# A change to a kernel

A Trainium2 kernel in raw Bass. Each change is traced through the code before it is run; then its result is given, and at the end why.

## The inputs

From the reference program:

~~~python
D_MODEL = 1024
BATCH = 1
SEQ = 512
DEPTH = 2
RET_HEADS = 4
RET_QK_DIM = 128
RET_V_DIM = 256
RET_QK_W = RET_HEADS * RET_QK_DIM
RET_V_W = RET_HEADS * RET_V_DIM
RET_CHUNK = 128
ROPE_BASE = 10000.0
POOL_WINDOWS = (2, 4, 8, 16)
POOL_GROUPS = 4
POOL_GROUP_DIM = D_MODEL // 8
POOL_W = POOL_GROUPS * POOL_GROUP_DIM
N_BRANCH = 2
IN_W = 2 * RET_QK_W + 2 * RET_V_W + POOL_W + N_BRANCH * D_MODEL
IN_SPLITS = (RET_QK_W, 2 * RET_QK_W, 2 * RET_QK_W + RET_V_W, 2 * RET_QK_W + 2 * RET_V_W,
             2 * RET_QK_W + 2 * RET_V_W + POOL_W, 2 * RET_QK_W + 2 * RET_V_W + POOL_W + D_MODEL)
N_EXPERTS = 16
N_GROUPS = 4
EXPERTS_PER_GROUP = N_EXPERTS // N_GROUPS
TOP_K = 2
D_EXPERT = D_MODEL // 2
MOE_BLOCK = 256
EPS = 1e-6
kernel_name = "hybrid_retention_pool_grouped_moe_adaln"
_drawn_inputs = setup_inputs
def setup_inputs(seed: int = 0) -> dict:
    key = jax.random.key(seed)
    ks = jax.random.split(key, 20)
    f32 = jnp.float32
    nrm = lambda k, shape, sc: jax.random.normal(k, shape, f32) * sc
    return {
        "x": nrm(ks[0], (BATCH, SEQ, D_MODEL), 1.0),
        "c": nrm(ks[1], (BATCH, D_MODEL), 1.0),
        "w_ada": nrm(ks[2], (DEPTH, D_MODEL, 6 * D_MODEL), 0.5 * D_MODEL ** -0.5),
        "b_ada": nrm(ks[3], (DEPTH, 6 * D_MODEL), 0.02),
        "norm1_g": 1.0 + nrm(ks[4], (DEPTH, D_MODEL), 0.02),
        "norm2_g": 1.0 + nrm(ks[5], (DEPTH, D_MODEL), 0.02),
        "w_in": nrm(ks[6], (DEPTH, D_MODEL, IN_W), D_MODEL ** -0.5),
        "w_ret_o": nrm(ks[7], (DEPTH, RET_V_W, D_MODEL), RET_V_W ** -0.5),
        "pool_w": nrm(ks[8], (DEPTH, POOL_GROUPS, POOL_GROUP_DIM, POOL_GROUP_DIM), POOL_GROUP_DIM ** -0.5),
        "pool_scale": 1.0 + nrm(ks[9], (DEPTH, POOL_W), 0.1),
        "w_pool_o": nrm(ks[10], (DEPTH, POOL_W, D_MODEL), POOL_W ** -0.5),
        "w_out": nrm(ks[11], (DEPTH, D_MODEL, D_MODEL), D_MODEL ** -0.5),
        "w_router": nrm(ks[12], (D_MODEL, N_EXPERTS), D_MODEL ** -0.5),
        "b_router": nrm(ks[13], (N_EXPERTS,), 0.01),
        "w_e_gate": nrm(ks[14], (DEPTH, N_EXPERTS, D_MODEL, D_EXPERT), D_MODEL ** -0.5),
        "w_e_up": nrm(ks[15], (DEPTH, N_EXPERTS, D_MODEL, D_EXPERT), D_MODEL ** -0.5),
        "w_e_down": nrm(ks[16], (DEPTH, N_EXPERTS, D_EXPERT, D_MODEL), D_EXPERT ** -0.5),
        "final_g": 1.0 + nrm(ks[17], (D_MODEL,), 0.02),
    }
def setup_inputs(seed=0):
    import zlib
    import numpy as np
    out = dict(_drawn_inputs(seed))
    spreads = {}
    factors = {}
    for name, (base, spread) in spreads.items():
        noise = np.random.default_rng([zlib.crc32(name.encode()), seed]).standard_normal(out[name].shape)
        drawn = base * np.exp(spread * noise) if base else spread * noise
        out[name] = __import__('jax').numpy.asarray(drawn.astype(out[name].dtype))
    for name, factor in factors.items():
        out[name] = (out[name] * factor).astype(out[name].dtype)
    return out
~~~

## The kernel

This version passes the check below. Parts that the changes do not touch are left out, as marked.

~~~python
from contextlib import ExitStack
import numpy as np
import concourse.bass as bass
from concourse import mybir
F32 = mybir.dt.float32
F32R = mybir.dt.float32r
I32 = mybir.dt.int32
ALU = mybir.AluOpType
ACT = mybir.ActivationFunctionType
AX = mybir.AxisListType.X
P = 128
D = 1024
T = 512
DEPTH = 2
NT = T // P
# ... lines 16 to 37 left out
ADA_PIECES = 4
RAW_SLOTS = 8
W_SLOTS = 4
PRE = 4 * ADA_PIECES
RAW_MIX = MIX + NADA * ADA_PIECES
# ... lines 43 to 49 left out
ADA_GROUPS = [g for g, (name, n) in enumerate(GROUPS) if n == ADA_PIECES and name[0] not in "qO"]
# ... lines 51 to 76 left out
UNIT_LIST = [("h1", 8), ("q", 4), ("k", 4), ("y", 8), ("pw", 4), ("h2", 8)]
UNITS = dict(UNIT_LIST)
UNIT0 = {name: sum(n for _, n in UNIT_LIST[:i]) for i, (name, _) in enumerate(UNIT_LIST)}
NUNIT = sum(UNITS.values())
SPLIT_LIST = [u for u in UNIT_LIST if u[0] not in ("q", "k", "h2")]
# ... lines 82 to 86 left out
SPLIT0 = {name: sum(n for _, n in SPLIT_LIST[:i]) for i, (name, _) in enumerate(SPLIT_LIST)}
NSPLIT = sum(n for _, n in SPLIT_LIST)
CONST_WIDTH = [("ident", P), ("causal", P), ("before", P), ("ones", P), ("iota", P), ("early", 64),
               ("xi", 4), ("vscale", 4), ("slotid", 8), ("rev16", 16), ("rev4", 4),
               ("ecap", 16), ("blockid", NOV), ("eid", 16), ("eps", 1), ("wr", 8 * NE), ("br", NE),
               ("fold", NE)]
CONST_AT = {}
# ... lines 94 to 111 left out
def constants():
# ... lines 113 to 117 left out
    put("ident", np.eye(P))
    put("causal", (i[None, :] >= i[:, None]))
    put("before", (i[:, None] < i[None, :]))
    put("ones", np.ones((P, P)))
# ... lines 122 to 133 left out
    put("eps", np.full((P, 1), EPS))
    put("fold", i[:, None] % 32 == np.arange(NE)[None, :])
# ... lines 136 to 140 left out
    both = np.stack([np.concatenate([cos, cos], 1), np.concatenate([-sin, sin], 1)])
    return np.ascontiguousarray(both.reshape(2, NT, P, DK).transpose(2, 0, 1, 3).astype(np.float32))
def build(nc, w, x_in, c_in, consts, rotary, ada_rows, pool_w, pool_scale, final_g, out):
# ... lines 144 to 149 left out
    with ExitStack() as ctx:
        def sem(name):
            return ctx.enter_context(nc.semaphore(name))
# ... lines 153 to 162 left out
        hT_hi = sb("hT_hi", [P, 8, T], F32R, region(16))
        hT_lo = sb("hT_lo", [P, 8, T], F32R, region(16))
# ... lines 165 to 169 left out
        A = region(32)
# ... lines 171 to 186 left out
        scaled = sb("scaled", [P, 8, T], F32, A)
# ... lines 188 to 212 left out
        first_part = sb("first_part", [P, 512], F32, Dr + 5120)
        first_rows = sb("first_rows", [32, P], F32, Dr + 7168)
        first_turned = sb("first_turned", [P, 4, 2, 4], F32, Dr + 7680)
        first_cols = sb("first_cols", [P, 4, 4], F32, Dr + 7808)
# ... lines 217 to 229 left out
        ada_acc = sb("ada_acc", [P, 2, 512], F32, region(4))
# ... lines 231 to 235 left out
        before_r = sb("before_r", [P, P], F32R, const_at + 4 * CONST_AT["before"][0])
# ... lines 237 to 250 left out
        cond_raw = small("cond_raw", 8)
        ones_r = small("ones_r", P, F32R)
# ... lines 253 to 296 left out
        spare = small("spare", 1)
# ... lines 298 to 302 left out
        def k(name):
            o, n = CONST_AT[name]
            return const[:, o:o + n]
        ps = ctx.enter_context(nc.psum_tensor("ps", [P, 8, 512], F32))
        ident = k("ident")
# ... lines 308 to 315 left out
        unit_hi = sem("unit_hi")
        unit_free = sem("unit_free")
        x_landed = [sem(f"x_landed{t}") for t in range(NT)]
        first_rows_landed = sem("first_rows_landed")
        first_w_landed = [sem(f"first_w_landed{q}") for q in range(FIRST_W)]
        cond_ready = sem("cond_ready")
        first_used = sem("first_used")
        left_landed = [sem(f"left_landed{j}") for j in range(ADA_PIECES)]
        column_used = sem("column_used")
        column_summed = sem("column_summed")
# ... lines 326 to 331 stand in the diff
        first_sum = sem("first_sum")
        c_landed = sem("c_landed")
        ada_add_clear = sem("ada_add_clear")
        consts_landed = sem("consts_landed")
        cond_sig = sem("cond_sig")
        x_std_ready = sem("x_std_ready")
        h_ready = sem("h_ready")
        rot_done = sem("rot_done")
# ... lines 340 to 420 left out
        def unit_value(l, name, n):
            return l * NUNIT + (UNIT0[name] + n + 1)
# ... lines 423 to 434 left out
        def _(sp):
# ... lines 436 to 445 left out
            def column_half_load(a, j, part, semaphore):
                cols = slice(256 * part, 256 * part + 256)
                sp.dma_start(raw[:, j].rearrange("p (i n) -> p i n", i=2)[:, :, cols],
                             w[bass.ds(ADA_PIECES * a + j, 1)].rearrange("o p (i n) -> (o p) i n", i=2)[:, :, cols]
                             ).then_inc(semaphore, 16)
# ... lines 451 to 453 left out
            def x_load(t):
                sp.dma_start(x[:, t], x_in[:, t * D:(t + 1) * D]).then_inc(x_landed[t], 16)
# ... lines 456 to 458 left out
                sp.wait_ge(w_used, w_done(l, MIX + RING_TO - 7))
                for t in range(2):
                    sp.dma_start(pair_early[t][:], y_tiles[t]).then_inc(pair_in[t], 16)
                sp.dma_start(pair_2[:], y_tiles[2]).then_inc(pair_in[2], 16)
                for j in range(2):
                    sp.dma_start(pair_3[j][:], y_tiles[3][:, j]).then_inc(pair_in[3], 16)
            def first_q_load(j):
# ... lines 466 to 476 stand in the diff
                column_half_load(2, j, 1, landed[j])
            first_w_load(1)
            for j in range(ADA_PIECES):
                first_load(ADA_PIECES * 3 + j, ADA_PIECES + j)
            first_w_load(2)
            first_w_load(3)
            sp.wait_ge(first_used, 2)
            for j in range(ADA_PIECES):
# ... lines 485 to 487 left out
            for j in range(ADA_PIECES):
                sp.wait_ge(column_used, j + 1)
                first_load(ADA_PIECES + j, j)
            first_q_load(2)
            first_q_load(3)
            sp.wait_ge(column_used, 2 * ADA_PIECES)
# ... lines 494 to 532 left out
            r = e * EXP + n
            return ahead[:, r - RAW_SLOTS] if RAW_SLOTS <= r < RAW_SLOTS + AHEAD else raw[:, r % RAW_SLOTS]
        def stream_piece(l, q, r):
            return first_w[:, q] if l == 0 and q < FIRST_W else raw[:, r % RAW_SLOTS]
        @block.scalar
        def _(act):
            act.sem_inc(state_ready, 3)
            act.dma_start(cond_raw[:], c_in).then_inc(c_landed, 16)
# ... lines 541 to 550 stand in the diff
                else:
                    act.wait_ge(landed[r % RAW_SLOTS], land_value(l, r))
                act.wait_ge(w_used, l * PROD + (q + 1))
                act.activation(w_hi[:, q % W_SLOTS], stream_piece(l, q, r), ACT.Copy).then_inc(w_hi_ready, 1)
            def early_high(l, q):
                r = RAW_OF_W[q]
                act.wait_ge(landed[r % RAW_SLOTS], land_value(l, r))
                act.wait_ge(w_used, l * PROD + (q + 1) - W_SLOTS - 2)
                act.activation(w_hi[:, q % W_SLOTS], raw[:, r % RAW_SLOTS], ACT.Copy).then_inc(early_hi, 1)
            def row_deviations(t):
                act.activation(squares[:], x[:, t], ACT.Square, accum_out=x_ss[:, t:t + 1])
                act.drain()
                act.activation(x_std[:, t:t + 1], x_ss[:, t:t + 1], ACT.Sqrt, bias=k("eps"),
                               scale=1.0 / D).then_inc(x_std_ready, 1)
            def first_half_squares(t):
                act.activation(squares[:, 0:512], x[:, t, 0:512], ACT.Square, accum_out=x_ss0[:, t:t + 1])
                act.drain()
                act.activation(x_ms0[:, t:t + 1], x_ss0[:, t:t + 1], ACT.Identity, bias=k("eps"), scale=1.0 / D)
# ... lines 569 to 572 left out
            def full_deviation(t):
                act.activation(x_std[:, t:t + 1], x_ss[:, t:t + 1], ACT.Sqrt, bias=x_ms0[:, t:t + 1],
                               scale=1.0 / D).then_inc(x_std_ready, 1)
            def x_copy(l, t, halves=(0, 1)):
                for j in halves:
                    n = 2 * t + j
                    act.wait_ge(unit_ready, unit_value(l, "h2", n))
                    act.activation(hT[:, 4 * j:4 * j + 4, t * P:(t + 1) * P],
                                   ps[:, 4 + (UNIT0["h2"] + n) % 2].rearrange("p (a b) -> p a b", a=4),
                                   ACT.Copy).then_inc(unit_free, 1)
            def last_parts_copy(l):
                act.wait_ge(parts_ready, l * 2 + 2)
                act.activation(lg_parts[:, 3 * P:T], ps[:, 1, 0:P], ACT.Copy).then_inc(parts_copied, 1)
            def unit_hi_half(l, name, n, dst, scale=1.0):
                act.wait_ge(unit_ready, unit_value(l, name, n))
                bank = 4 + (UNIT0[name] + n) % 2
                act.activation(dst, ps[:, bank].rearrange("p (a b) -> p a b", a=4) if len(dst.shape) == 3 else ps[:, bank],
                               ACT.Copy, scale=scale).then_inc(unit_hi, 1)
            def norm_hi(l, name, t):
                for j in range(2):
                    unit_hi_half(l, name, 2 * t + j, hT_hi[:, 4 * j:4 * j + 4, t * P:(t + 1) * P])
            def retention_head(l, h):
                for n in range(3):
                    i = 3 * h + n
                    act.wait_ge(kv_used, l * 12 + (i + 1 + 2))
                    act.activation(state[:, n], kv_sum[:, n], ACT.Copy, scale=GAMMA_C[h]).then_inc(state_ready, 1)
# ... lines 599 to 606 left out
            def head_deviations(l, pair):
                act.activation(y_std[:, 8 * pair:8 * pair + 8], y_ss[:, 8 * pair:8 * pair + 8], ACT.Sqrt,
                               bias=k("eps"), scale=1.0 / DV).then_inc(y_std_ready, 1)
# ... lines 610 to 614 left out
            def read_group(l, g):
                name = ORDER[l][g]
                for t in range(NT):
                    if name == "k" or (name == "q" and l == 0):
                        copy_rows(l, name, t)
                    elif name in ("v0", "v1"):
                        half = int(name[1])
                        acc_wait(l, g, t)
                        for j in range(2):
                            h = 2 * half + j
                            last = act.activation(y[:, t, h * DV:(h + 1) * DV], ps[:, t, j * DV:(j + 1) * DV],
                                                  ACT.Copy, scale=k("vscale")[:, h:h + 1])
                        last.then_inc(acc_free, 1)
                    elif name == "u":
# ... lines 629 to 631 left out
                        act.activation(u[:, t], ps[:, t], ACT.Copy).then_inc(acc_free, 1)
# ... lines 633 to 660 left out
            def copy_rows(l, name, t):
# ... lines 662 to 664 left out
                act.activation(dst, ps[:, t], ACT.Copy).then_inc(acc_free, 1)
            def merged_high(l, b):
                act.wait_ge(merged_add, l * 8 + (b + 1))
                act.activation(hT_hi[:, b], merged[:, b // 4, b % 4], ACT.Copy).then_inc(merged_hi, 1)
            def during(l, name, j):
                if name == "q" and l:
                    copy_rows(l, "q", j)
                elif name in ("v0", "v1"):
                    which, dst = ("q", qT) if name == "v0" else ("k", kT)
                    act.wait_ge(unit_ready, unit_value(l, which, j))
                    act.activation(dst[:, :, j * P:(j + 1) * P],
                                   ps[:, 4 + (UNIT0[which] + j) % 2].rearrange("p (a b) -> p a b", a=HEADS),
                                   ACT.Copy).then_inc(unit_free, 1)
                elif name in Y_UNITS and j in Y_UNITS[name]:
                    act.wait_ge(mix_ready, l + 1)
                    for n in Y_UNITS[name][j]:
                        half, t = divmod(n, NT)
                        unit_hi_half(l, "y", n, yT_hi[:, 4 * half:4 * half + 4, t * P:(t + 1) * P])
                elif name == "ar0":
                    for g in PW_UNITS[j]:
                        unit_hi_half(l, "pw", g, ypT_hi[:, g], scale=pscale[:, g:g + 1])
# ... lines 686 to 688 left out
            def expert(l, e):
# ... lines 690 to 693 left out
                def hi_e(n):
# ... lines 695 to 700 left out
                    before = ring_before(r)
                    if before is None:
                        act.wait_ge(raw_used, raw_value(l, RAW_MIX + r - RAW_SLOTS))
                    else:
                        act.wait_ge(w_used, w_done(l, MIX + before))
                    act.activation(ring_hi(r), expert_piece(e, n), ACT.Copy).then_inc(w_hi_ready, 1)
# ... lines 707 to 709 left out
                def hidT(half):
                    act.wait_ge(hidT_ready, E * 2 + (half + 1))
                    act.activation(hidT_hi[:, 256 * half:256 * half + 256], ps[:, 6 + half, 0:256],
                                   ACT.Copy).then_inc(hidT_hi_ready, 1)
                pieces = pieces_during(e)
                if last:
# ... lines 716 to 730 left out
                    act.activation(spare[:], k("eps"), ACT.Sqrt)
                    act.wait_ge(hot_last_turned, l + 1)
                    act.activation(slot_last[:], ps[:, 4].rearrange("p (a b) -> p a b", a=NT), ACT.Copy).then_inc(slot_last_ready, 1)
# ... lines 734 to 745 left out
                    hidT(1)
                    hi_e(next(pieces))
                    gathered_hi(E + 1, 1 - odd)
                    for n in pieces:
                        hi_e(n)
            def gathered_hi(E, slot):
                for j in range(2):
                    act.wait_ge(xgT_ready, E * 2 + (j + 1 + 2))
# ... lines 754 to 762 stand in the diff
                act.activation(hT_hi[:, kb], scaled[:, kb], ACT.Identity,
                               bias=first_cols[:, kb // 4, kb % 4:kb % 4 + 1]).then_inc(shifted_hi, 1)
            def first_deviation(t):
                act.wait_ge(x_landed[t], 16)
                row_deviations(t)
# ... lines 768 to 784 stand in the diff
            shifted_high(2)
            shifted_high(3)
            hi(0, 5, RAW_OF_W[5])
            read_group(0, 0)
            shifted_high(4)
            shifted_high(5)
            hi(0, 6, RAW_OF_W[6])
            shifted_high(6)
            shifted_high(7)
            hi(0, 7, RAW_OF_W[7])
            for l in range(DEPTH):
                if l:
                    for q in range(EARLY, W_SLOTS):
                        hi(l, q, RAW_OF_W[q])
                    for t in range(NT):
                        act.wait_ge(x_final, l * NT + (t + 1))
                        row_deviations(t)
                        norm_hi(l, "h1", t)
# ... lines 803 to 824 left out
                act.activation(spare[:], k("eps"), ACT.Exp)
# ... lines 826 to 830 left out
                for e in range(NE):
                    if e == NE - 1:
                        act.wait_ge(ov_count_ready, l + 1)
                        before, count = overflow_blocks(act, l)
                    expert(l, e)
                with act.If(count > 0):
                    apart(act)
                    with act.Fori(0, count) as slot:
                        b = slot + before
# ... lines 840 to 844 left out
                        act.activation(spare[:], k("eps"), ACT.Sqrt)
# ... lines 846 to 850 left out
        def _(v):
# ... lines 852 to 854 left out
            v.sem_inc(unit_free, 2)
# ... lines 856 to 865 left out
            v.tensor_tensor(cond[:], cond[:], cond_raw[:], ALU.mult)
            v.drain()
            v.tensor_copy(cond_wide[:], cond[:].unsqueeze(2).broadcast_to([P, 8, 32])).then_inc(cond_ready, 1)
            def lo(l, q, r):
                v.wait_ge(w_hi_ready, l * PROD + (q + 1))
                v.tensor_tensor(w_lo[:, q % W_SLOTS], stream_piece(l, q, r), w_hi[:, q % W_SLOTS],
                                ALU.subtract).then_inc(raw_used, 1)
            def early_low(l, q):
                v.wait_ge(early_hi, (l - 1) * EARLY + (q + 1))
                v.tensor_tensor(w_lo[:, q % W_SLOTS], raw[:, RAW_OF_W[q] % RAW_SLOTS], w_hi[:, q % W_SLOTS], ALU.subtract)
            def ada_products(j, slot, acc):
                for i in range(2):
                    piece = raw[:, slot, 512 * i:512 * i + 512]
                    c = cond[:, 2 * j + i:2 * j + i + 1]
                    if j == 0 and i == 0:
                        one = v.tensor_scalar(ada_acc[:, acc], piece, c, None, ALU.mult)
                    else:
                        one = v.scalar_tensor_tensor(ada_acc[:, acc], piece, c, ada_acc[:, acc], ALU.mult, ALU.add)
# ... lines 884 to 887 left out
            def ada_finish(a_all, scale):
# ... lines 889 to 891 left out
                if scale:
# ... lines 893 to 895 left out
            def first_table():
                v.wait_ge(first_turned_ready, 1)
                v.tensor_copy(first_turned[:], ps[:, 7, 128:160].rearrange("p (a k n) -> p a k n", a=4, k=2))
                v.drain()
                v.scalar_tensor_tensor(first_turned[:, 2:4, 0], first_turned[:, 2:4, 0], 1.0, first_turned[:, 2:4, 1],
                                       ALU.add, ALU.mult)
            def first_part_copy(part):
                v.wait_ge(first_used, part + 1)
                cols = slice(256 * part, 256 * part + 256) if part < 2 else slice(0, 512)
# ... lines 905 to 917 stand in the diff
                for i in range(2):
                    piece = raw[:, slot, 512 * i:512 * i + 512]
                    c = cond[:, 2 * j + i:2 * j + i + 1]
                    if j == 0 and i == 0:
                        one = v.tensor_scalar(ada_acc[:, acc], piece, c, None, ALU.mult)
                    else:
                        one = v.scalar_tensor_tensor(ada_acc[:, acc], piece, c, ada_acc[:, acc], ALU.mult, ALU.add)
                    if i == 1:
                        one.then_inc(column_used, 1)
                    last = v.drain()
                if j == ADA_PIECES - 1:
                    last.then_inc(column_summed, 1)
            def inverse_deviation(before, t):
                v.wait_ge(x_std_ready, before + (t + 1))
                v.reciprocal(x_rs[:, t:t + 1], x_std[:, t:t + 1])
                v.drain()
            def first_normed(t):
# ... lines 935 to 942 stand in the diff
                                       ALU.add, ALU.subtract).then_inc(shifted_lo, 1)
            def norm_tile(l, which, name, t):
                if t == 0 and (l or which):
                    v.wait_ge(norm_rows, l * 64 + 32 * which)
                if t >= 2 and which == 0:
                    v.wait_ge(unit_ready, unit_value(l, name, 2 * (t - 2) + 1))
                h = h2[t] if which else h_nat[:, t % 2]
# ... lines 950 to 953 left out
            def norm_lo(l, name, t):
                for j in range(2):
                    unit_lo_half(l, name, 2 * t + j, hT_hi, hT_lo, t, j)
            def unit_lo_half(l, name, n, dst_hi, dst_lo, t, j):
                bank = 4 + (UNIT0[name] + n) % 2
                v.wait_ge(unit_hi, l * NSPLIT + (SPLIT0[name] + n + 1))
                where = (slice(None), slice(4 * j, 4 * j + 4), slice(t * P, (t + 1) * P))
                v.tensor_tensor(dst_lo[where], ps[:, bank].rearrange("p (a b) -> p a b", a=4), dst_hi[where],
                                ALU.subtract).then_inc(unit_free, 1)
# ... lines 963 to 1004 left out
            def retention(l):
# ... lines 1006 to 1023 left out
                def y_tiles(h, part, bank):
                    v.wait_ge(y_ready, l * 8 + (2 * h + part + 1))
                    for n in (2 * part, 2 * part + 1):
# ... lines 1027 to 1053 left out
            def window_means(l):
                for i, w in enumerate(WINDOWS):
                    src = (mixT, sums, mixT, sums)[i]
                    v.tensor_tensor(src[:, i, 0:16], src[:, i, 0:16], k("early")[:, 16 * i:16 * i + 16], ALU.mult)
                    v.scalar_tensor_tensor(mixT[:, i, 16:T], src[:, i, 16:T], 1.0 / w, u[:, i, 16:T], ALU.mult, ALU.subtract)
                v.drain()
                for i in range(4):
                    src = (mixT, sums, mixT, sums)[i]
                    one = v.tensor_tensor(mixT[:, i, 0:16], src[:, i, 0:16], u[:, i, 0:16], ALU.subtract)
# ... lines 1063 to 1082 left out
            def merged_low(l, b):
                v.wait_ge(merged_hi, l * 8 + (b + 1))
                v.tensor_tensor(hT_lo[:, b], merged[:, b // 4, b % 4], hT_hi[:, b], ALU.subtract).then_inc(merged_ready, 1)
            def during(l, name, j):
# ... lines 1087 to 1103 left out
                elif name == "ar0":
                    for n in PW_UNITS[j]:
                        v.wait_ge(unit_hi, l * NSPLIT + (SPLIT0["pw"] + n + 1))
                        v.scalar_tensor_tensor(ypT_lo[:, n], ps[:, 4 + (UNIT0["pw"] + n) % 2], pscale[:, n:n + 1],
                                               ypT_hi[:, n], ALU.mult, ALU.subtract).then_inc(unit_free, 1)
# ... lines 1109 to 1131 left out
            def ada_pieces(l, q):
                for a, j in ada_pieces_at(q):
# ... lines 1134 to 1140 left out
                    if j == ADA_PIECES - 1:
# ... lines 1142 to 1146 left out
            def both_chosen(dst, at_expert):
# ... lines 1148 to 1150 left out
                v.tensor_reduce(dst[:], rt[:].rearrange("p (s e) -> p s e", e=NE), AX, ALU.add)
# ... lines 1152 to 1162 left out
            def route_tokens(l):
# ... lines 1164 to 1179 left out
                v.tensor_reduce(r1[:], lg3, AX, ALU.max)
                v.drain()
                v.tensor_tensor(lg3, lg3, wide(r1[:]), ALU.subtract).then_inc(max_off, 1)
                v.drain()
                beaten_by(beats[:].rearrange("p (s n) -> p s n", n=16), lg4)
                v.tensor_reduce(ranks[:], beats[:].rearrange("p (a b) -> p a b", b=4), AX, ALU.add)
# ... lines 1186 to 1189 left out
                v.tensor_reduce(s4[:], rt[:, 0:64].rearrange("p (s e) -> p s e", e=4), AX, ALU.add)
# ... lines 1191 to 1193 left out
                v.tensor_reduce(group_rank[:], group_beats[:].rearrange("p (a b) -> p a b", b=4), AX, ALU.add)
# ... lines 1195 to 1237 left out
            def pair_shares():
# ... lines 1239 to 1241 left out
                v.tensor_reduce(top[:], rt[:].rearrange("p (s e) -> p s e", e=NE), AX, ALU.add)
# ... lines 1243 to 1249 left out
            def pair_weights():
# ... lines 1251 to 1255 left out
                v.tensor_tensor(w_early[:], w_slots[:], w_both[:], ALU.subtract)
                tt(w_last[:], w_both[:, 0:4], w_both[:, 4:8], ALU.add)
            def last_hot(l):
# ... lines 1259 to 1262 left out
                for j in range(2):
                    one = v.tensor_scalar(diag_w[:, j], ident, w_early[:, 4 * j + 2:4 * j + 3], None, ALU.mult)
                one.then_inc(hot_last_ready, 1)
            def overflow_count():
# ... lines 1267 to 1272 left out
                v.tensor_reduce(ov_range_f[:, 1:2], ovn[:], AX, ALU.add)
# ... lines 1274 to 1276 left out
            def overflow_tables(l):
# ... lines 1278 to 1285 left out
                tt(ovd[:, 16:32], ovc[:, 16:32], ovn[:], ALU.subtract)
# ... lines 1287 to 1293 left out
                v.tensor_reduce(ovt2[:, 0:NOV], t3, AX, ALU.add)
# ... lines 1295 to 1300 left out
                tt(ovd[:, 16:32], ovd[:, 16:32], k("ecap"), ALU.subtract)
# ... lines 1302 to 1309 left out
            def gathered_lo(E, slot, halves=(0, 1)):
                for j in halves:
                    v.wait_ge(xgT_hi_ready, E * 2 + (j + 1))
                    cols = slice(512 * j, 512 * j + 512)
                    v.tensor_tensor(xgT_lo[:, slot, cols], ps[:, 4 + j], xgT_hi[:, slot, cols],
                                    ALU.subtract).then_inc(xgT_lo_ready, 1)
            def expert(l, e):
# ... lines 1317 to 1320 left out
                def lo_e(n):
# ... lines 1322 to 1325 left out
                    v.tensor_tensor(ring_lo(e * EXP + n), expert_piece(e, n), ring_hi(e * EXP + n),
                                    ALU.subtract).then_inc(raw_used, 1)
# ... lines 1328 to 1331 left out
                def hidT(half):
                    v.wait_ge(hidT_hi_ready, E * 2 + (half + 1))
                    cols = slice(256 * half, 256 * half + 256)
                    v.tensor_tensor(hidT_lo[:, cols], ps[:, 6 + half, 0:256], hidT_hi[:, cols],
                                    ALU.subtract).then_inc(hidT_lo_ready, 1)
                def rows_ready(before):
                    v.wait_ge(w_used, l * PROD + (MIX + EXP * before + EXP + W_SLOTS))
                    v.wait_ge(row_stored[before % 2], l * STORED[before % 2] + (before // 2) * 16 + 32)
                def rows_out(before):
                    rows_ready(before)
                    v.tensor_tensor(y_out[:, before % 2].rearrange("p (h n) -> p h n", h=2), ps[:, 2:4],
# ... lines 1343 to 1400 left out
            def weighted_pair(t, weights, parts=(0, 1)):
                for j in parts:
                    v.scalar_tensor_tensor(x[:, t], pair(t, j), weights[:, 4 * j + t:4 * j + t + 1], x[:, t], ALU.mult, ALU.add)
                    v.drain()
            def combine(l, t, parts=(0, 1)):
                v.wait_ge(pair_in[t], (l + 1) * PAIR_DMAS[t])
                weighted_pair(t, w_early, parts)
# ... lines 1408 to 1418 left out
            for l in range(DEPTH):
                if l == 0:
# ... lines 1421 to 1425 left out
                    lo(0, 0, RAW_OF_W[0])
                    first_low(0)
                    first_low(1)
                    first_part_copy(1)
                    first_scale(2, 2, 2, 4)
                    lo(0, 1, RAW_OF_W[1])
                    first_low(2)
                    first_low(3)
# ... lines 1434 to 1448 stand in the diff
                    lo(0, 4, RAW_OF_W[4])
                    shifted_low(2)
# ... lines 1451 to 1459 stand in the diff
                    lo(0, 6, RAW_OF_W[6])
                    shifted_low(6)
                    shifted_low(7)
                    lo(0, 7, RAW_OF_W[7])
                    v.drain()
                    v.sem_inc(x_final, NT)
                else:
# ... lines 1467 to 1469 left out
                    norm_tile(l, 0, "h1", 0)
                    last_add(l - 1, 1)
                    lo(l, 2, RAW_OF_W[2])
                    norm_lo(l, "h1", 0)
                    lo(l, 3, RAW_OF_W[3])
                    norm_tile(l, 0, "h1", 1)
                    last_add(l - 1, 2)
                    norm_lo(l, "h1", 1)
                    combine(l - 1, 3, [0])
                    norm_tile(l, 0, "h1", 2)
                    combine(l - 1, 3, [1])
                    norm_lo(l, "h1", 2)
                    last_add(l - 1, 3)
                    norm_tile(l, 0, "h1", 3)
                    norm_lo(l, "h1", 3)
# ... lines 1485 to 1505 left out
                for e in range(NE):
                    if e == NE - 1:
                        before, count = overflow_blocks(v, l)
                    expert(l, e)
                with v.If(count > 0):
# ... lines 1511 to 1515 left out
                    with v.Fori(0, count) as slot:
                        b = slot + before
# ... lines 1518 to 1565 left out
        def _(pe):
# ... lines 1567 to 1572 left out
            def product(l, g, j, t):
                name, n = ORDER[l][g], GROUPS[g][1]
                left_hi, left_lo = {"P": (ypT_hi, ypT_lo), "R": (yT_hi, yT_lo)}.get(name[0], (hT_hi, hT_lo))
# ... lines 1576 to 1596 left out
            def group(l, g):
                name, n = ORDER[l][g], GROUPS[g][1]
                if name == "P0":
                    units_done(l, "pw")
                for j in range(n):
                    for t in range(NT):
                        if (name, j, t) == ("g0", 0, 0):
                            pe.wait_ge(kv_used, l * 12 + (12 + 2))
                        if (name, j, t) == ("g0", 0, 1):
                            pe.wait_ge(y_read, l * 16 + (16 + 2))
# ... lines 1607 to 1613 stand in the diff
                            ada_reduce(l * NADA + ADA_AFTER[g], ADA_AFTER[g] % 2)
                        if name in ("v0", "v1") and t == 2:
                            which, src = ("q", q_rot) if name == "v0" else ("k", k_rot)
                            pe.wait_ge(rot_done, l * 8 + (4 * (which == "k") + j + 1))
                            transposes(l, which, j, src[:, j])
                        if (name, j, t) in Y_AT:
                            m = Y_AT[(name, j, t)]
                            half, tile = divmod(m, NT)
# ... lines 1622 to 1638 left out
            def unit(l, name, n):
                pe.wait_ge(unit_free, l * NUNIT + (UNIT0[name] + n + 1))
                return ps[:, 4 + (UNIT0[name] + n) % 2]
            def units_done(l, name):
                n = UNITS[name]
                pe.wait_ge(unit_free, l * NUNIT + (UNIT0[name] + n + 2))
            def transposes(l, name, n, src):
                bank = unit(l, name, n)
                for i in range(4):
                    one = pe.transpose(bank[:, i * P:(i + 1) * P], src[:, i * P:(i + 1) * P], ident)
# ... lines 1649 to 1654 stand in the diff
                    one = pe.transpose(bank[:, t * P:(t + 1) * P], x[:, t, kb * P:(kb + 1) * P], ident)
                one.then_inc(unit_ready, 1)
            def first_products(j, tiles):
# ... lines 1658 to 1668 stand in the diff
                for j in range(2):
                    transposes(l, "h1", 2 * t + j, h_nat[:, t % 2, 512 * j:512 * j + 512])
            def x_transposes(l, t, halves=(0, 1)):
                for j in halves:
                    pe.wait_ge(x_added, l * 8 + (4 * j + t + 1))
                    transposes(l, "h2", 2 * t + j, x[:, t, 512 * j:512 * j + 512])
            def keep_busy(n):
                for _ in range(n):
                    pe.matmul(ps[:, 0], ones_r[:], ones_r[:].unsqueeze(1).broadcast_to([P, 4, P]), start=True, stop=True)
            def router_parts(l, t0, t1):
                for i in range(8):
                    if i % 4 == 0:
                        pe.wait_ge(unit_free, unit_value(l, "h2", 2 * (t1 - 1) + i // 4) + 2)
# ... lines 1682 to 1686 left out
            def router_logits(l, t):
                dst = ps[:, 2, 0:NE] if t == NT - 1 else ps[:, 6, NE * t:NE * t + NE]
                return pe.matmul(dst, lg_parts[:, t * P:(t + 1) * P], k("fold"), start=True, stop=True)
            def retention(l):
# ... lines 1691 to 1705 left out
                def y_tiles(h, part, bank):
                    if part == 0:
                        pe.wait_ge(score_masked, l * HEADS + (h + 1))
                    for n in (2 * part, 2 * part + 1):
# ... lines 1710 to 1738 left out
            def ada_reduce(a_all, slot):
# ... lines 1740 to 1742 left out
                for i in range(4):
                    one = pe.matmul(ps[32 * i:32 * i + 32, 7, 0:P], k("ones")[:, 0:32], ada_acc[:, slot, i * P:(i + 1) * P],
# ... lines 1745 to 1764 left out
            def hot_last_turn(l):
                pe.wait_ge(hot_last_ready, l + 1)
                for t in range(NT):
                    one = pe.transpose(ps[:, 4, t * P:(t + 1) * P], hot_last[:, t], ident)
# ... lines 1769 to 1796 left out
            def gathered_transposes(l, e):
                turn = l * 3 + e // XG_SLOTS if e % XG_SLOTS == 0 else (l * NE + e) // XG_SLOTS + 1
                pe.wait_ge(gathered[e % XG_SLOTS], 16 * turn)
                for j in range(2):
                    for i in range(4):
                        c = (4 * j + i) * P
                        one = pe.transpose(ps[:, 4 + j, i * P:(i + 1) * P], xg[e % XG_SLOTS][:, c:c + P], ident)
                    one.then_inc(xgT_ready, 1)
            def expert(l, e):
# ... lines 1806 to 1840 left out
                def hidden_transposes(half):
                    pe.wait_ge(hid_ready, E * 2 + (half + 1))
                    for i in range(2):
                        c = 256 * half + i * P
                        one = pe.transpose(ps[:, 6 + half, i * P:(i + 1) * P], hid[:, c:c + P], ident)
# ... lines 1846 to 1859 left out
            def first_columns(part):
                for c in range(8):
                    j, i = divmod(c, 2)
                    if i == 0:
                        if part:
                            pe.wait_ge(landed[j], 16)
                        else:
                            pe.wait_ge(left_landed[j], 16)
                    quadrant = slice(32 * (c % 4), 32 * (c % 4) + 32)
                    mm = pe.matmul(ps[quadrant, 6, 256 * part:256 * part + 256], cond_wide[:, c],
                                   raw[:, j, 512 * i + 256 * part:512 * i + 256 * part + 256], start=c < 4, stop=c >= 4)
                mm.then_inc(first_used, 1)
            def first_second_scale():
                for c in range(8):
                    j, i = divmod(c, 2)
                    if i == 0:
                        pe.wait_ge(landed[ADA_PIECES + j], 16)
                    if c == 0:
                        pe.wait_ge(first_part_ready, 2)
                    quadrant = slice(32 * (c % 4), 32 * (c % 4) + 32)
# ... lines 1880 to 1915 stand in the diff
            first_transposes(6)
# ... lines 1917 to 1923 stand in the diff
                pe.wait_ge(y_copied, l * NE + 1)
                if l:
                    last_rows_pairs(l - 1)
                    norm_transposes(l, 0)
                    last_rows(l - 1, 2)
                    for t in range(NT):
                        pe.wait_ge(unit_free, unit_value(l, "h1", 2 * t + 1) + 2)
                        group_tile(l, 0, t)
# ... lines 1932 to 1936 left out
                for g in range(1, NGROUP - 1):
                    if ORDER[l][g] == "ap1":
                        pe.wait_ge(norm_pack_landed, l * 16 + 16)
                        pe.transpose(ps[:, 6, 96:112], norm_pack[:], ident[0:16, 0:16]).then_inc(norm_cols_ready, 1)
                    if NAMES[g] == "O0":
                        pe.wait_ge(router_scaled, l + 1)
                        pe.matmul(ps[:, 6, 80:96], k("ones"), wr_shift[:, 0:NE], start=True, stop=True).then_inc(router_shift, 1)
# ... lines 1944 to 1959 left out
                keep_busy(16)
                pe.wait_ge(chosen_ready, l + 1)
                pe.matmul(ps[:, 7, 0:NE * NT], before_r[:], chosen[:], start=True, stop=False)
                for s in range(1, NT):
                    one = pe.matmul(ps[:, 7, NE * s:NE * NT], ones_r[:], chosen[:, 0:NE * (NT - s)], start=False, stop=s == NT - 1)
                one.then_inc(pos_ready, 1)
                for s in range(NT):
                    one = pe.matmul(ps[:, 6, 480:496], ones_r[:], chosen[:, NE * s:NE * s + NE], start=s == 0, stop=s == NT - 1)
                one.then_inc(pos_ready, 1)
                keep_busy(2)
                pe.wait_ge(acc_free, acc_value(l, NGROUP - 1, NT - 1))
                first_rows_selected(l)
                for e in range(NE):
                    if e == NE - 1:
                        pe.wait_ge(ov_count_ready, l + 1)
                        before, count = overflow_blocks(pe, l)
                    expert(l, e)
                with pe.If(count > 0):
# ... lines 1978 to 1980 left out
                    with pe.Fori(0, count) as slot:
                        b = slot + before
# ... lines 1983 to 1988 left out
                        for i in range(8):
                            one = pe.transpose(ps[:, 4 + i // 4, (i % 4) * P:(i % 4 + 1) * P], o_x[:, i * P:(i + 1) * P], ident)
                        one.then_inc(ov_step, 1)
                        pe.wait_ge(ov_step, b * OV_STEPS + 5)
                        for n in range(EXP):
                            if n == 8:
                                pe.wait_ge(ov_step, b * OV_STEPS + 15)
                                for i in range(4):
                                    one = pe.transpose(ps[:, 6, i * P:(i + 1) * P], o_hid[:, i * P:(i + 1) * P], ident)
# ... lines 1998 to 2017 left out
        def _(pool):
# ... lines 2019 to 2046 left out
            for l in range(DEPTH):
# ... lines 2048 to 2055 left out
                pool.wait_ge(unit_ready, unit_value(l, "h1", 7))
# ... lines 2057 to 2102 left out
                for e in range(NE):
                    if e == NE - 1:
                        pool.wait_ge(ov_count_ready, l + 1)
                        before, count = overflow_blocks(pool, l)
                    expert(l, e)
                with pool.If(count > 0):
# ... lines 2109 to 2111 left out
                    with pool.Fori(0, count) as slot:
                        b = slot + before
# ... lines 2114 to 2141 left out
def weight_stream(w_ada, w_in, w_ret_o, w_pool_o, w_out, w_gate, w_up, w_down):
# ... lines 2143 to 2146 left out
    for c in range(4):
        for j in range(ADA_PIECES):
# ... lines 2149 to 2217 left out
~~~

## The check

Each version is built for the chip and then run in the instruction-level simulator with its race detector on. The run must end, and the outputs must be finite and agree with the reference within bounds. A version can fail by a data race, a semaphore race, a deadlock, NaN or inf, wrong values, a read of memory that it has not written, or a refusal by the build. The simulator fills memory that was never written with NaN and refuses most reads of bytes that still belong to an earlier tile.

## Change 1, to the kernel above

~~~diff
--- before.py
+++ after.py
@@ -326,6 +326,7 @@
         first_turned_ready = sem("first_turned_ready")
         first_cols_ready = sem("first_cols_ready")
         first_lo = sem("first_lo")
+        ones_ready = sem("ones_ready")
         shifted_hi = sem("shifted_hi")
         shifted_lo = sem("shifted_lo")
         first_part_ready = sem("first_part_ready")
@@ -466,11 +467,9 @@
                 sp.wait_ge(first_used, 3)
                 sp.sem_inc(landed[W_SLOTS + j], 16)
                 first_load(PRE + stored_piece(0, W_SLOTS + j), W_SLOTS + j)
-            for t in range(NT - 1):
+            for t in range(NT):
                 x_load(t)
-            column_half_load(2, 0, 0, left_landed[0])
-            x_load(NT - 1)
-            for j in range(1, ADA_PIECES):
+            for j in range(ADA_PIECES):
                 column_half_load(2, j, 0, left_landed[j])
             first_w_load(0)
             for j in range(ADA_PIECES):
@@ -541,10 +540,9 @@
             act.wait_ge(c_landed, 16)
             act.activation(cond[:], cond_raw[:], ACT.Sigmoid).then_inc(cond_sig, 1)
             act.dma_start(first_rows[:], ada_rows[0:4].rearrange("a (i p) -> (a i) p", p=P)).then_inc(first_rows_landed, 16)
+            act.activation(spare[:], cond_raw[:, 0:1], ACT.Sqrt, scale=0.0)
             act.wait_ge(consts_landed, 16)
-            act.activation(before_r[:], k("before"), ACT.Copy)
-            act.activation(ones_r[:], k("ones"), ACT.Copy)
-            act.activation(spare[:], k("eps"), ACT.Sqrt)
+            act.activation(ones_r[:], k("ones"), ACT.Copy).then_inc(ones_ready, 1)
             def hi(l, q, r):
                 if l == 0 and q < FIRST_W:
                     act.wait_ge(first_w_landed[q], 16)
@@ -754,9 +752,15 @@
                     act.activation(xgT_hi[:, slot, 512 * j:512 * j + 512], ps[:, 4 + j], ACT.Copy).then_inc(xgT_hi_ready, 1)
             def first_hi(kb):
                 act.wait_ge(first_cols_ready, (1, 1, 2, 2, 3, 3, 3, 3)[kb])
-                scale = first_cols[:, 2 + kb // 4, kb % 4:kb % 4 + 1]
-                unit_hi_half(0, "h1", kb, hT_hi[:, kb], scale=scale)
-                act.activation(scaled[:, kb], ps[:, 4 + (UNIT0["h1"] + kb) % 2], ACT.Copy, scale=scale).then_inc(unit_free, 1)
+                unit_hi_half(0, "h1", kb, hT_hi[:, kb], scale=first_cols[:, 2 + kb // 4, kb % 4:kb % 4 + 1])
+            def first_scaled(kb):
+                act.activation(scaled[:, kb], ps[:, 4 + (UNIT0["h1"] + kb) % 2], ACT.Copy,
+                               scale=first_cols[:, 2 + kb // 4, kb % 4:kb % 4 + 1]).then_inc(unit_free, 1)
+            def first_pair(kb):
+                first_hi(kb)
+                first_hi(kb + 1)
+                first_scaled(kb)
+                first_scaled(kb + 1)
             def shifted_high(kb):
                 act.wait_ge(first_cols_ready, 4 + kb // 4)
                 act.wait_ge(w_used, w_done(0, kb // 2))
@@ -768,17 +772,14 @@
             for t in range(NT):
                 first_deviation(t)
             hi(0, 0, RAW_OF_W[0])
-            first_hi(0)
-            first_hi(1)
+            first_pair(0)
+            act.activation(before_r[:], k("before"), ACT.Copy)
             hi(0, 1, RAW_OF_W[1])
-            first_hi(2)
-            first_hi(3)
+            first_pair(2)
             hi(0, 2, RAW_OF_W[2])
-            first_hi(4)
-            first_hi(5)
+            first_pair(4)
             hi(0, 3, RAW_OF_W[3])
-            first_hi(6)
-            first_hi(7)
+            first_pair(6)
             shifted_high(0)
             shifted_high(1)
             hi(0, 4, RAW_OF_W[4])
@@ -905,13 +906,18 @@
                 v.tensor_copy(first_part[:, cols], ps[:, 6, cols]).then_inc(first_part_ready, 1)
             def first_scale(n, a, c0, c1):
                 v.wait_ge(first_sum, n)
-                v.tensor_tensor(first_cols[:, a, c0:c1], ps[:, 7, 4 * a + c0:4 * a + c1], first_turned[:, a, 1, c0:c1], ALU.mult)
+                parts = ps[:, 7, P * c0:P * c1].rearrange("p (k q r) -> p k q r", q=4, r=32)
+                v.tensor_reduce(first_cols[:, a, c0:c1], parts[:, :, :, 0], AX, ALU.add)
+                v.drain()
+                v.tensor_tensor(first_cols[:, a, c0:c1], first_cols[:, a, c0:c1], first_turned[:, a, 1, c0:c1], ALU.mult)
                 v.drain()
                 v.tensor_tensor(first_cols[:, a, c0:c1], first_cols[:, a, c0:c1], first_turned[:, a, 0, c0:c1],
                                 ALU.add).then_inc(first_cols_ready, 1)
             def first_shift(n, a):
                 v.wait_ge(first_sum, n)
-                v.tensor_tensor(first_cols[:, a], ps[:, 7, 4 * a:4 * a + 4], first_turned[:, a, 0], ALU.add
+                v.tensor_reduce(first_cols[:, a], ps[:, 7].rearrange("p (k r) -> p k r", k=4), AX, ALU.add)
+                v.drain()
+                v.tensor_tensor(first_cols[:, a], first_cols[:, a], first_turned[:, a, 0], ALU.add
                                 ).then_inc(first_cols_ready, 1)
             def column_products(j, slot, turn, acc):
                 v.wait_ge(landed[slot], 16 * turn)
@@ -935,8 +941,10 @@
                 inverse_deviation(0, t)
                 v.tensor_scalar(x[:, t], x[:, t], x_rs[:, t:t + 1], None, ALU.mult).then_inc(h_ready, 1)
             def first_low(kb):
-                v.wait_ge(unit_free, unit_value(0, "h1", kb) + 2)
-                v.tensor_tensor(hT_lo[:, kb], scaled[:, kb], hT_hi[:, kb], ALU.subtract).then_inc(first_lo, 1)
+                v.wait_ge(unit_hi, SPLIT0["h1"] + kb + 1)
+                v.scalar_tensor_tensor(hT_lo[:, kb], ps[:, 4 + (UNIT0["h1"] + kb) % 2],
+                                       first_cols[:, 2 + kb // 4, kb % 4:kb % 4 + 1], hT_hi[:, kb],
+                                       ALU.mult, ALU.subtract).then_inc(first_lo, 1)
             def shifted_low(kb):
                 v.wait_ge(shifted_hi, kb + 1)
                 v.scalar_tensor_tensor(hT_lo[:, kb], scaled[:, kb], first_cols[:, kb // 4, kb % 4:kb % 4 + 1], hT_hi[:, kb],
@@ -1434,15 +1442,14 @@
                     first_part_copy(2)
                     first_scale(3, 3, 0, 4)
                     lo(0, 2, RAW_OF_W[2])
-                    column_products(0, 0, 2, 1)
                     first_low(4)
                     first_low(5)
+                    column_products(0, 0, 2, 1)
                     lo(0, 3, RAW_OF_W[3])
-                    column_products(1, 1, 2, 1)
                     first_low(6)
                     first_low(7)
-                    column_products(2, 2, 2, 1)
-                    column_products(3, 3, 2, 1)
+                    for j in range(1, ADA_PIECES):
+                        column_products(j, j, 2, 1)
                     first_shift(4, 0)
                     shifted_low(0)
                     shifted_low(1)
@@ -1451,9 +1458,8 @@
                     shifted_low(3)
                     column_products(0, 0, 3, 0)
                     lo(0, 5, RAW_OF_W[5])
-                    column_products(1, 1, 3, 0)
-                    column_products(2, 2, 3, 0)
-                    column_products(3, 3, 3, 0)
+                    for j in range(1, ADA_PIECES):
+                        column_products(j, j, 3, 0)
                     first_shift(5, 1)
                     shifted_low(4)
                     shifted_low(5)
@@ -1607,7 +1613,7 @@
                         if l == 0 and name == "q" and t == 0:
                             pe.wait_ge(shifted_lo, 2 * j + 2)
                             if j == 1:
-                                column_sums(1, 0, 2)
+                                column_turned(0, 2)
                         if name == "O0" and t == 0:
                             pe.wait_ge(merged_ready, l * 8 + (2 * j + 2))
                         if (j, t) == (0, 3) and ADA_AFTER.get(g, NADA) < columns(l):
@@ -1649,6 +1655,8 @@
                 one.then_inc(unit_ready, 1)
             def first_transposes(kb):
                 bank = unit(0, "h1", kb)
+                if kb >= 2:
+                    pe.wait_ge(first_lo, kb - 1)
                 for t in range(NT):
                     if kb == 0:
                         pe.wait_ge(h_ready, t + 1)
@@ -1658,11 +1666,11 @@
                 pe.wait_ge(first_lo, 2 * j + 2)
                 for t in tiles:
                     product(0, 0, j, t)
-            def column_sums(a, acc, n):
+            def column_turned(acc, n):
                 pe.wait_ge(column_summed, n)
+                pe.wait_ge(first_cols_ready, n + 2)
                 for i in range(4):
-                    one = pe.matmul(ps[:, 7, 4 * a + i:4 * a + i + 1], ada_acc[:, acc, i * P:(i + 1) * P], k("ones")[:, 0:1],
-                                    start=True, stop=True)
+                    one = pe.transpose(ps[:, 7, i * P:(i + 1) * P], ada_acc[:, acc, i * P:(i + 1) * P], ident)
                 one.then_inc(first_sum, 1)
             def norm_transposes(l, t):
                 pe.wait_ge(h_ready, l * 8 + (t + 1))
@@ -1880,36 +1888,35 @@
                     mm = pe.matmul(ps[quadrant, 6], cond_wide[:, c], raw[:, ADA_PIECES + j, 512 * i:512 * i + 512],
                                    start=c < 4, stop=c >= 4)
                 mm.then_inc(first_used, 1)
-            def first_second_fold():
-                pe.wait_ge(first_part_ready, 3)
-                for i in range(4):
-                    one = pe.matmul(ps[:, 7, 12 + i:13 + i], first_part[:, i * P:(i + 1) * P], k("fold")[:, 0:1],
-                                    start=True, stop=True)
-                one.then_inc(first_sum, 1)
             def first_fold(part):
                 pe.wait_ge(first_part_ready, part + 1)
-                for i in (2 * part, 2 * part + 1):
-                    one = pe.matmul(ps[:, 7, 8 + i:9 + i], first_part[:, i * P:(i + 1) * P], k("fold")[:, 0:1],
-                                    start=True, stop=True)
+                if part == 2:
+                    pe.wait_ge(first_cols_ready, 2)
+                for i in ((0, 1), (2, 3), (0, 1, 2, 3))[part]:
+                    one = pe.transpose(ps[:, 7, i * P:(i + 1) * P], first_part[:, i * P:(i + 1) * P], ident)
                 one.then_inc(first_sum, 1)
             pe.wait_ge(consts_landed, 16)
             pe.wait_ge(first_rows_landed, 16)
             pe.transpose(ps[:, 7, 128:160], first_rows[:], ident[0:32, 0:32]).then_inc(first_turned_ready, 1)
             pe.wait_ge(cond_ready, 1)
             first_columns(0)
+            pe.wait_ge(ones_ready, 1)
+            keep_busy(2)
+            first_fold(0)
             first_transposes(0)
-            first_fold(0)
             first_transposes(1)
+            keep_busy(6)
             first_products(0, [0, 1])
             first_columns(1)
+            first_products(0, [2])
+            first_fold(1)
             first_transposes(2)
-            first_fold(1)
             first_transposes(3)
-            first_products(0, [2, 3])
+            first_products(0, [3])
+            first_second_scale()
             first_products(1, [0, 1])
-            first_second_scale()
+            first_fold(2)
             first_transposes(4)
-            first_second_fold()
             first_transposes(5)
             first_products(1, [2, 3])
             first_products(2, [0, 1])
@@ -1917,7 +1924,7 @@
             first_transposes(7)
             first_products(2, [2, 3])
             first_products(3, [0, 1])
-            column_sums(0, 1, 1)
+            column_turned(1, 1)
             first_products(3, [2, 3])
             apart(pe)
             for l in range(DEPTH):
~~~

### Trace

**Step 1. Hunks in order.**
- Semaphores: `ones_ready` is added.
- SP: all four `x_load(t)` now come first, then `column_half_load(2, j, 0, left_landed[j])`.
- ACT start: the `spare` Sqrt reads `cond_raw` with scale 0.0; the `ones_r` copy increments `ones_ready`; the `before_r` copy leaves.
- ACT `first_hi` is split into `first_hi` and `first_scaled`, wrapped by `first_pair`; `before_r` is copied after `first_pair(0)`.
- DVE `first_scale` and `first_shift` reduce wide parts of bank 7.
- DVE `first_low` reads PSUM bank 4 or 5 instead of `scaled`.
- DVE order: `column_products` move behind `first_low`.
- PE: `column_turned`, a new `first_fold`, a `first_lo` wait in `first_transposes`, added `keep_busy` on bank 0, and a new call order.

**Step 2. Does the new fold arithmetic equal the old?** `first_columns` writes quadrant `c % 4` from `cond_wide[:, c]`, whose 32 columns are equal, so rows 0, 32, 64 and 96 of `first_part` hold the four partial sums. The old fold column selected those rows. Now `pe.transpose(ps[:, 7, i * P:(i + 1) * P], first_part[...], ident)` puts row r at column 128i + r. `parts[:, :, :, 0]` takes r = 0 of each 32 and sums q = 4.
For `first_scale(2, 2, 2, 4)` the slice is columns 256:512, k = 2, giving [P, 2, 4] reduced to [P, 2]; `first_fold(1)` writes i = 2, 3, the same columns. For `first_scale(3, 3, 0, 4)`, i = 0..3 and k = 4. `first_shift` sums all 128 transposed rows, as the ones column did. `column_turned(1, 1)` and `column_turned(0, 2)` keep the old acc and n. Values agree. Each reduce has one fp32 PSUM input, and a `drain` separates it from its reader.

**Step 3. Are the wide writes to bank 7 ordered after its readers?** `first_fold(1)` waits for `first_part_ready` 2, incremented by `first_part_copy(1)`, which follows `first_low(0)` on DVE; the ACT value behind that one needed `first_cols_ready` 1, so the first scale is done. `first_fold(2)` adds `first_cols_ready` 2, so the second scale is done. `column_turned(1, 1)` waits for 3, and `column_turned(0, 2)` for 4. Each count is reached by the last reader's following instruction, after a drain.
`first_fold(0)` also writes columns 0:256, over 128:160 where `first_table` reads. It waits for `first_part_ready` 1. The lines that place `first_table()` against `first_part_copy(0)` are left out (1421 to 1425). The printed lines show no conflict.

**Step 4. Bank 6 and `first_part`.** `first_columns(1)` comes after `first_fold(0)`, so the first copy out of bank 6 has finished. `first_second_scale` waits for `first_part_ready` 2. `first_part_copy(2)` overwrites `first_part` after `first_used` 3, which PE raises behind both folds in program order, and the Trainium skill's TensorE page says matmuls complete in that order.

**Step 5. Unit banks 4 and 5.** Transposes kb need `unit_free` at kb + 1, starting from 2, and for kb >= 2 `first_lo` at kb - 1.
- kb = 2: `unit_free` 3 means `first_scaled(0)` is done, `first_lo` 1 means `first_low(0)` is done.
- kb = 5: 6 and 4, so unit 3 is read by both engines.
- kb = 7: 8 and 6.

The next unit, q, reuses banks 4 and 5, and its wait on `unit_free` does not cover DVE. PE has by then passed `first_products(3, ...)` with `pe.wait_ge(first_lo, 2 * j + 2)` = 8, so that gap is shut.

**Step 6. Do ACT and DVE read one bank at once?** After `first_hi(0)` raises `unit_hi` to 1, DVE runs `first_low(0)` on bank 4; ACT runs `first_hi(1)` on bank 5, then `first_scaled(0)` on bank 4. Nothing orders `first_low(0)` against `first_scaled(0)`. Both only read, so no byte is raced. The Trainium skill's PSUM page nevertheless counts two engines' reads of one bank and quadrant as a collision on the chip. Whether the simulator's detector objects to a read beside a read is not shown. This remains a real hazard of the change, and the largest doubt.

**Step 7. `first_low` operands.** One PSUM tensor, an SBUF [P, 1] scalar and SBUF `hT_hi`: legal. `first_cols` was written earlier on DVE, with its completion implied by `first_cols_ready` through ACT and `unit_hi`. `scaled` is now read by `shifted_low` only after `shifted_hi`, which ACT raises after `first_scaled`. The overwriting `shifted_high(kb)` waits for `w_done(0, kb // 2)`, and that product waited for `first_lo`.

**Step 8. Is there a cycle?** PE: `first_fold(0)` needs `first_part_copy(0)`, which needs `first_used` 1 already issued, and `ones_ready`, which ACT raises before `first_deviation`. The old order ran `first_transposes(0)` before that fold, so DVE's `first_normed` calls cannot sit behind a wait for `first_sum` 1.
`first_products(0, [0, 1])` needs `first_lo` 2, from units 0 and 1 transposed before it. `first_fold(1)` needs `first_used` 2, just issued. Transposes 2 need `first_scaled(0)`. DVE reaches `first_part_copy(2)` after `first_low(3)`; `first_used` 3 precedes products 1, and `first_products(1, [0, 1])` needs `first_lo` 4 and `lo(0, 1)`, both earlier on DVE. Then `first_fold(2)` gives `first_sum` 3, and `first_hi(4)` gets `first_cols_ready` 3. Units 6 and 7 need `first_low(5)` and `first_scaled(5)`, both upstream.
`column_products` 1..3 now follow `first_low(7)`, which delays SP's reloads of slots 1 to 3 and `first_q_load(2)`. Nothing up to `first_low(7)` reads those; `lo(0, 3)` uses `first_w[3]`, loaded earlier. No cycle is found.

**Step 9. `keep_busy`.** It writes bank 0 from `ones_r` after `pe.wait_ge(ones_ready, 1)`. No accumulator has been started there: tile 0 of the first product comes later on the same queue. Tiles [0, 1], [2], [3] cover all four once.

**Step 10. Remaining ACT and SP edits.** `cond_raw` is covered by `act.wait_ge(c_landed, 16)`; 0.0 times a finite value has a finite root, and `spare` only warms a table. `before_r` is converted in place from `const` after `consts_landed`; PE uses it much later, behind `chosen_ready`, with many ACT increments between. The SP order changes no semaphore count. The total of semaphores cannot be formed; one is added.

**Step 11. Weighing.** Every write has a closing wait in the printed lines, apart from the left-out place of `first_table`. The riskiest access is DVE's direct PSUM read in `first_low`. Reuse of its banks is closed by `pe.wait_ge(first_lo, kb - 1)` and, at the end, by the wait for `first_lo` 8. The unordered shared reads of step 6 would make B if the detector counts them. The forecast is a pass, with that reservation.

Verdict before the run: it passes the check (chance of passing: 70 in 100).

### Result

The version failed with a data race.

~~~text
PsumBankConflict: PSUM bank conflict (core 0): Activation READ(ps) and the earlier DVE READ(ps) both use PSUM bank 4, partitions 0-31, and nothing orders them: the earlier instruction is DVE instruction #23 and engine Activation is only synchronized with DVE instructions through #21.
Prior Instruction I-4247 : DVE TensorScalarPtr wait:S[unit_hi]>=1 out=[dt.float32r@hT_lo_53_set:[[4096, 128], [1, 512]]] in=[dt.float32@ps_set+2048:[[4096, 128], [1, 512]], dt.float32@first_cols_102_set+8:[[16, 128], [1, 1]], dt.float32r@hT_hi_52_set:[[4096, 128], [1, 512]]] op0=AluOpType.mult reverse0=False op1=AluOpType.subtract reverse1=False apply_transpose=False is_tensor_scalar_addr=False is_scalar_tensor_tensor=True is_tensor_tensor_scan=False negate_second_output=False  update:S[first_lo]++1
Current Instruction I-1473 : ACT Activation out=[dt.float32@scaled_76_set:[[4096, 128], [1, 512]]] in=[dt.float32@ps_set+2048:[[4096, 128], [1, 512]], 0, dt.float32@first_cols_102_set+8:[[16, 128], [1, 1]], 0] func=ActivationFunctionType.Copy  update:S[unit_free]++1
~~~

## Trying a fix

Step 6 found this fault. The earlier access, DVE #23 with `wait:S[unit_hi]>=1`, is `first_low(0)`; the current one, the Activation that writes `scaled`, is `first_scaled(0)`. Both read bank 4, and ACT is synchronized only through DVE #21. The new `first_low` lacks the old `unit_free` ordering; `first_scaled(kb)` needs `first_lo` at `kb + 1`, for every kb.

~~~diff
--- before.py
+++ after.py
@@ -755,4 +755,5 @@
                 unit_hi_half(0, "h1", kb, hT_hi[:, kb], scale=first_cols[:, 2 + kb // 4, kb % 4:kb % 4 + 1])
             def first_scaled(kb):
+                act.wait_ge(first_lo, kb + 1)
                 act.activation(scaled[:, kb], ps[:, 4 + (UNIT0["h1"] + kb) % 2], ACT.Copy,
                                scale=first_cols[:, 2 + kb // 4, kb % 4:kb % 4 + 1]).then_inc(unit_free, 1)
~~~

Every `first_scaled(kb)` now follows the DVE read of its bank, while the next transposes already follow both readers. No cycle appears: ACT issues both `first_hi` calls before the wait, and each pair of `first_low` calls needs only those and earlier `hi` copies. `first_lo` has one printed producer and reaches 8. The remaining risk is a hidden fault in bank 7, where `first_fold(0)` moved ahead of the transposes and the place of `first_table()` is left out. Chance of passing: 86 in 100.

The patched version passed the check.

The pass confirms the cure: each `first_scaled(kb)` now reads its bank after `first_low(kb)`, though the patched version was not run on a chip. It gives up the overlap of those two reads, makes the Activation queue wait until DVE has finished `first_low(kb)`, and keeps the direct PSUM read. The forecast's reason for finding no cycle was too short: `first_low(4)` also stands behind `first_part_copy(2)` and `first_scale(3, 3, 0, 4)`, whose work `first_hi(4)` has already waited for, and `first_low(6)` stands behind `column_products(0, 0, 2, 1)`, which waits for a second load into slot 0. The lines that issue that load are not all printed, so there the absence of a cycle rests on the run. The wait `pe.wait_ge(first_lo, kb - 1)` now repeats what `unit_free` implies. The bank 7 risk in the forecast rested on left-out lines, and the check found no fault there.

## Why change 1 failed

The deciding rule is in the Trainium skill's PSUM page: two engines in one bank and quadrant collide, reads against reads included, with an error and mostly wrong data for the readers. A chip would be harmed whenever the two reads overlap in time (not run). Before the change `first_low` read `scaled` in SBUF after `unit_free`, so only ACT read the bank.

The trace in hindsight. Step 6 found the exact pair and named the hazard, but gave it too little weight: it set "Both only read, so no byte is raced" beside it and left open whether the detector objects. The PSUM page that it cites counts reads against reads as a collision. That and the missing wait in `first_scaled` spoke for a failure before the run, though the printed check does not say that the detector covers bank conflicts.

Step 11 drew the wrong verdict: it rested on every write having a closing wait and on the closed reuse of the banks, kept the concurrent reads only as a reservation, and forecast a pass. Steps 5 and 8 recount correctly: kb = 5 needs `unit_free` 6 and `first_lo` 4, and no cycle appears.

To carry over. When a change makes two engines access one PSUM bank, for instance by moving a Vector operand from an SBUF copy to the bank that ScalarE also reads, check that something orders the two accesses wherever they share a quadrant. Two reads conflict there as well; accesses to different banks or to different quadrants do not.
